# A change to a kernel

A Trainium2 kernel in raw Bass. Each change is traced through the code before it is run; then its result is given, and at the end why.

## The inputs

From the reference program:

~~~python
D_MODEL = 1024
BATCH = 1
SEQ = 256
DEPTH = 2
CONV_WIDTH = 512
CONV_K = 3
SSM_WIDTH = 512
SSM_GROUP = 16
SSM_GROUPS = SSM_WIDTH // SSM_GROUP
SSM_STATE = 64
DT_MIN = 0.001
DT_MAX = 0.1
ATTN_HEADS = 8
HEAD_DIM = 64
ATTN_WIDTH = ATTN_HEADS * HEAD_DIM
IDX_HEADS = 4
IDX_DIM = 64
TOPK_MAX = 256
Q_BLOCK = 128
ROPE_THETA = 10000.0
N_BRANCH = 3
D_FF_DENSE = 2816
N_EXPERTS = 8
TOP_K_EXPERTS = 2
D_FF_EXPERT = 3584
N_DENSE_LAYERS = (DEPTH + 1) // 2
N_MOE_LAYERS = DEPTH // 2
EPS = 1e-6
IN_SIZES = (CONV_WIDTH, CONV_WIDTH, CONV_WIDTH, SSM_WIDTH, ATTN_WIDTH, HEAD_DIM, HEAD_DIM,
            IDX_HEADS * IDX_DIM, IDX_DIM, IDX_HEADS, N_BRANCH * D_MODEL)
IN_COLS = sum(IN_SIZES)
kernel_name = "hybrid_conv_s5_dsa_moe_block"
~~~

The reference program's inputs, by name, type and shape:

~~~text
x: float32 [1, 256, 1024]
ln1_g: float32 [2, 1024]
w_in: float32 [2, 1024, 6084]
conv_w: float32 [2, 3, 512]
ssm_lam_re: float32 [2, 32, 64]
ssm_lam_im: float32 [2, 32, 64]
ssm_log_dt: float32 [2, 32]
ssm_b_re: float32 [2, 32, 64, 16]
ssm_b_im: float32 [2, 32, 64, 16]
ssm_c_re: float32 [2, 32, 16, 64]
ssm_c_im: float32 [2, 32, 16, 64]
ssm_d: float32 [2, 512]
ssm_w_glu: float32 [2, 512, 512]
q_norm_g: float32 [2, 64]
k_norm_g: float32 [2, 64]
w_out_a: float32 [2, 512, 1024]
w_out_b: float32 [2, 512, 1024]
w_out_c: float32 [2, 512, 1024]
w_o: float32 [2, 1024, 1024]
ln2_g: float32 [2, 1024]
ffn_w1: float32 [1, 1024, 2816]
ffn_w3: float32 [1, 1024, 2816]
ffn_w2: float32 [1, 2816, 1024]
router_w: float32 [1, 1024, 8]
moe_w1: float32 [1, 8, 1024, 3584]
moe_w3: float32 [1, 8, 1024, 3584]
moe_w2: float32 [1, 8, 3584, 1024]
~~~

## The kernel

This version passes the check below. Parts that the changes do not touch are left out, as marked.

~~~python
from contextlib import ExitStack
import numpy as np
import concourse.bass as bass
from concourse import mybir
ALU = mybir.AluOpType
ACT = mybir.ActivationFunctionType
F32 = mybir.dt.float32
F32R = mybir.dt.float32r
I32 = mybir.dt.int32
AX_X = mybir.AxisListType.X
P = 128
D = 1024
SEQ = 256
BLOCKS = SEQ // P
DEPTH = 2
KD = D // P
CONV = 512
SSM = 512
CT = CONV // P
GROUP = 16
STATE = 64
SCHUNKS = (SSM // GROUP) * STATE // P
HEADS = 8
HD = 64
# ... lines 25 to 33 left out
HALF = 512
# ... lines 35 to 38 left out
DENSE_STRIPES = FF_DENSE // DENSE_W
MOE_STRIPES = FF_EXPERT // HALF
MIX_CHUNKS = 35
DENSE_CHUNKS = 3 * DENSE_STRIPES
# ... lines 43 to 52 left out
PAR_LRE, PAR_LIM, PAR_LDT = 0, SCHUNKS, 2 * SCHUNKS
PAR_CW = 3 * SCHUNKS
PAR_D = PAR_CW + 3 * CT
PAR_GAIN = PAR_D + CT
PAR_CRE = PAR_GAIN + 10 * HD
PAR_CIM = PAR_CRE + SCHUNKS * 32
PAR_B = PAR_CIM + SCHUNKS * 32
PAR_W = PAR_B + CT * 2 * P
MAGIC = 12582912.0
PIO2 = (1.5703125, 4.837512969970703e-4, 7.54978995489188216e-8)
def mixer_stream(w_in, w_out_a, w_out_b, w_out_c, w_glu, w_o, layer):
    wi = w_in[layer].rearrange("(k p) n -> p k n", p=P)
    stripe = lambda col, width: [(wi[:, 4 * h:4 * h + 4, col:col + width], (4, width)) for h in range(2)]
# ... lines 66 to 75 left out
class Chain:
    def __init__(self, eng, sem):
        self.eng, self.sem, self.n = eng, sem, 0
    def step(self, ins):
        ins.then_inc(self.sem, 1)
        self.n += 1
    def join(self):
        self.eng.wait_ge(self.sem, self.n)
    def then(self, ins):
# ... lines 85 to 91 stand in the diff
        def sem(name):
            return ctx.enter_context(nc.semaphore(name))
        ps = ctx.enter_context(nc.psum_tensor("ps", [P, 8, HALF], F32))
# ... lines 95 to 99 left out
        hT_hi = sb("hT_hi", [P, KD, SEQ], F32R)
        hT_lo = sb("hT_lo", [P, KD, SEQ], F32R)
# ... lines 102 to 110 left out
        yac_hi = sb("yac_hi", [P, CT, SEQ], F32R, mix)
        yac_lo = sb("yac_lo", [P, CT, SEQ], F32R, mix)
        su = sb("su", [P, CT, SEQ], F32, mix)
        u_t = sb("u_t", [P, CT, SEQ], F32, mix)
        v_t = sb("v_t", [P, CT, SEQ + 2], F32, mix)
        par_sb = sb("par_sb", [P, PAR_W], F32, mix)
        qkT = sb("qkT", [P, 8, SEQ], F32, mix)
# ... lines 118 to 127 left out
        trig = sb("trig", [P, 32, SCHUNKS], F32, mix)
        pow_b = sb("pow_b", [P, 2, 16, SCHUNKS], F32, mix)
        pow_a = sb("pow_a", [P, 2, 16, SCHUNKS], F32, mix)
        table = sb("table", [P, 2, 2, SEQ], F32, mix)
        pool_t = sb("pool_t", [P, 2, SEQ], F32, mix)
        state = sb("state", [P, 2, SEQ], F32, mix)
        with ExitStack() as overlay:
            turn = sb("turn", [P, 2, 4, SEQ], F32, overlay)
# ... lines 136 to 138 left out
        gain_row = gate[:, 0, :]
# ... lines 140 to 169 left out
        names = """x_loaded consts rope_loaded gain_loaded par_loaded ss_done var_done std_done h_done hT_ps
            hT_hi_done hT_lo_done x_added out_stored zero_done
            su_copied q_copied kv_copied u_copied v_made conv_done ya_hi_done ya_lo_done
            gate_done gated mixed_done mixT_ps mixT_hi_done mixT_lo_done
# ... lines 174 to 180 stand in the diff
            pick_done gather_ps xg_hi_done xg_lo_done pickT_ps pickT_done y_hi_done y_lo_done scatter_ps acc_done
            final_done""".split()
        S = {n: sem(n) for n in names}
        block = ctx.enter_context(nc.Block())
        streams = [mixer_stream(w_in, w_out_a, w_out_b, w_out_c, w_glu, w_o, layer) for layer in range(DEPTH)]
        def slot_view(buf, n, shape):
            k, w = shape
            return buf[:, n % (RAW if buf is raw else SPLIT), 0:k * w].rearrange("p (k n) -> p k n", k=k)
# ... lines 189 to 193 left out
        def split_lo(dve, n, seen=None, width=CHUNK):
            dve.wait_ge(hi_done, n + 1 if seen is None else seen)
            dve.tensor_tensor(w_lo[:, n % SPLIT, 0:width], raw[:, n % RAW, 0:width],
# ... lines 197 to 202 stand in the diff
        @block.sync
        def _(sp):
            sp.dma_start(x_tok[:, :, :], x[0].rearrange("(b p) d -> p b d", p=P)).then_inc(S["x_loaded"], 16)
            def load(n, src, dst):
                if n >= RAW:
                    sp.wait_ge(lo_done, n - RAW + 1)
                sp.dma_start(dst, src).then_inc(raw_full[n % RAW], 16)
# ... lines 210 to 220 left out
            def dense():
# ... lines 222 to 232 left out
                last = n + DENSE_CHUNKS - 1
# ... lines 234 to 279 left out
        def _(pe):
# ... lines 281 to 285 left out
            def columns(n, bank, k0, nk, width, first, last, seen=None):
                pe.wait_ge(lo_done, n + 1 if seen is None else seen)
# ... lines 288 to 294 left out
            def channels(n, bank, k0, x_hi, x_lo, first, last):
                pe.wait_ge(lo_done, n + 1)
                for k in range(4):
                    for c in range(CT):
                        dst = ps[:, bank + c // 2, (c % 2) * SEQ:(c % 2 + 1) * SEQ]
# ... lines 300 to 307 left out
            def rows(n, k0, x_hi, x_lo, first, last, bank=0, blocks=BLOCKS, seen=None):
                pe.wait_ge(lo_done, n + 1 if seen is None else seen)
# ... lines 310 to 328 left out
            def bu(layer, j):
                if j == 0:
                    pe.wait_ge(S["su_copied"], layer + 1)
                    pe.wait_ge(S["par_loaded"], 16 * (layer + 1))
                else:
                    pe.wait_ge(S["turned"], 16 * layer + j)
# ... lines 335 to 340 left out
                mm.then_inc(S["bu_ps"], 1)
            def y_of(layer, j):
                pe.wait_ge(S["rotated"], SCHUNKS * layer + j + 1)
# ... lines 344 to 573 left out
            def experts(rnd):
# ... lines 575 to 612 left out
                def scatter(e):
# ... lines 614 to 616 left out
                    for b in range(BLOCKS):
                        for half in range(2):
                            dst = ps[:, 2 + half if b == 0 else 6 + half, :]
# ... lines 620 to 685 left out
        def _(act):
            act.dma_start(rope_sb[:, :, :, :], rope).then_inc(S["rope_loaded"], 16)
            def norm(i):
                if i == 0:
                    act.wait_ge(S["x_loaded"], 16)
                else:
                    act.wait_ge(S["x_added"], i)
                for b in range(BLOCKS):
                    act.activation(h_tok[:, b, :], x_tok[:, b, :], ACT.Square,
                                   accum_out=norm_ss[:, 0, b:b + 1]).then_inc(S["ss_done"], 1)
                act.wait_ge(S["var_done"], i + 1)
                act.activation(norm_ss[:, 2, :], norm_ss[:, 1, :], ACT.Sqrt).then_inc(S["std_done"], 1)
# ... lines 698 to 710 left out
            def softmax_exp(layer, i):
                n, keys = 4 * layer + i, (i // 2 + 1) * P
                act.wait_ge(S["shifted"], n + 1)
                for h in range(4):
                    ins = act.activation(probs[:, h, 0:keys], probs[:, h, 0:keys], ACT.Exp,
# ... lines 716 to 728 left out
                               ps[:, 6, 0:2 * P].rearrange("p (a n) -> p a n", a=2), ACT.Copy)\
                   .then_inc(S["yc_hi_done"], 1)
            def copy_qkT(layer, half):
# ... lines 732 to 747 stand in the diff
                sp(4)
                act.wait_ge(used, c0 + C_SU + 2)
                act.activation(flat(su[:, :, :]), banks(0, 2), ACT.Copy).then_inc(S["su_copied"], 1)
# ... lines 751 to 759 left out
                dst = h_tok
                for to, at, width in ((8, 0, 1), (9, 0, 1), (10, 2, IDX_HEADS), (14, 6, 1), (15, 6, 1)):
                    act.activation(dst[:, :, to * HD:(to + width) * HD], kv[:, :, at * HD:(at + width) * HD],
# ... lines 763 to 814 left out
                act.wait_ge(S["rotated"], SCHUNKS * (layer + 1))
# ... lines 816 to 836 left out
            def dense():
# ... lines 838 to 840 left out
                norm(1)
                split_hi(act, n + 2)
                turned_hi(1, S["hT_ps"], 0, S["hT_hi_done"])
# ... lines 844 to 850 stand in the diff
                        split_hi(act, m, t)
                        silu(2 * t + h + 1, n + 3 + 3 * h + 6 * t)
                        split_hi(act, m + 1, t)
                        split_hi(act, m + 2, t)
                        hidden_hi(2 * t + h + 1, 2)
                last = n + 5 + 6 * ((DENSE_STRIPES - 3) // 2)
                i = DENSE_STRIPES - 2
                split_hi(act, last)
                silu(i, last - 2 + 0)
                split_hi(act, last + 1)
                split_hi(act, last + 2)
                hidden_hi(i, 2)
                split_hi(act, last + 3)
                silu(i + 1, last + 1)
                hidden_hi(i + 1, 2)
            def route():
                norm(3)
# ... lines 868 to 871 left out
                act.activation(flat(rt[:, 2]), flat(rt[:, 1]), ACT.Exp).then_inc(S["exp_r"], 1)
            def experts(rnd):
# ... lines 874 to 886 left out
                def expert(e, last):
# ... lines 888 to 912 left out
                    act.wait_ge(used, n0 + (6 if last else 8) + 6 * (turns + t))
# ... lines 914 to 938 left out
        def _(dve):
            own = Chain(dve, dve_step)
            def norm(i, gains):
                dve.wait_ge(S["ss_done"], BLOCKS * (i + 1))
                dve.tensor_scalar(norm_ss[:, 1, :], norm_ss[:, 0, :], 1.0 / D, EPS, ALU.mult, ALU.add)\
                   .then_inc(S["var_done"], 1)
                dve.wait_ge(S["std_done"], i + 1)
                own.then(dve.reciprocal(norm_ss[:, 3, :], norm_ss[:, 2, :]))
                dve.wait_ge(S["gain_loaded"], 16 * (i + 1))
                for b in range(BLOCKS):
                    dve.scalar_tensor_tensor(h_tok[:, b, :], x_tok[:, b, :], norm_ss[:, 3, b:b + 1], gains,
                                             ALU.mult, ALU.mult).then_inc(S["h_done"], 1)
            def turned_lo(i, ready, bank, done):
                for q in range(4):
                    dve.wait_ge(ready, 4 * i + q + 1)
                    dve.tensor_tensor(flat(hT_lo[:, 2 * q:2 * q + 2, :]), ps[:, bank + q, :],
                                      flat(hT_hi[:, 2 * q:2 * q + 2, :]).bitcast(F32), ALU.subtract).then_inc(done, 1)
# ... lines 956 to 962 stand in the diff
                cos, sin = table[:, j % 2, 0, :], table[:, j % 2, 1, :]
                re, im = ps[:, 4, 0:SEQ], ps[:, 4, SEQ:2 * SEQ]
                own.step(dve.tensor_tensor(t[:, 0, :], re, cos, ALU.mult))
                own.step(dve.tensor_tensor(t[:, 1, :], im, sin, ALU.mult))
                own.step(dve.tensor_tensor(t[:, 2, :], im, cos, ALU.mult))
                dve.tensor_tensor(t[:, 3, :], re, sin, ALU.mult).then_inc(S["turned"], 1)
                own.join()
                own.step(dve.tensor_tensor(t[:, 0, :], t[:, 0, :], t[:, 1, :], ALU.add))
                dve.wait_ge(S["turned"], n + 1)
                own.step(dve.tensor_tensor(t[:, 2, :], t[:, 2, :], t[:, 3, :], ALU.subtract))
                own.join()
                mag = trig[:, 3, j:j + 1].broadcast_to([P, SEQ])
                dve.tensor_tensor_scan(t[:, 1, :], mag, t[:, 0, :], 0.0, ALU.mult, ALU.add).then_inc(S["scanned"], 1)
                dve.tensor_tensor_scan(t[:, 3, :], mag, t[:, 2, :], 0.0, ALU.mult, ALU.add).then_inc(S["scanned"], 1)
            def add_skip(layer, c):
                dve.wait_ge(S["y_ps"], SCHUNKS * layer + 4 * c + 4)
                at = (c % 2) * SEQ
                dve.scalar_tensor_tensor(su[:, c, :], su[:, c, :], par_sb[:, PAR_D + c:PAR_D + c + 1],
                                         ps[:, 5, at:at + SEQ], ALU.mult, ALU.add).then_inc(S["skip_done"], 1)
            def conv(layer):
                u2 = u_t
                for tap in range(3):
                    for c in range(CT):
                        w = par_sb[:, PAR_CW + tap * CT + c:PAR_CW + tap * CT + c + 1]
                        v = v_t[:, c, tap:tap + SEQ]
                        if tap == 0:
                            own.step(dve.tensor_scalar(u2[:, c, :], v, w, None, ALU.mult))
# ... lines 990 to 1040 left out
            def shift(layer, i):
# ... lines 1042 to 1044 left out
                dst = probs[:, :, 0:keys]
# ... lines 1046 to 1051 left out
                own.then(dve.tensor_reduce(rowinv[:, :], dst, AX_X, ALU.max))
                dve.tensor_scalar(rowmax[:, :], rowinv[:, :], -1.0, None, ALU.mult).then_inc(S["shifted"], 1)
            def normalise(layer, i):
                n, keys = 4 * layer + i, (i // 2 + 1) * P
                dve.wait_ge(S["exp_done"], 4 * (n + 1))
                own.then(dve.reciprocal(rowinv[:, :], rowsum[:, :]))
                dst = probs[:, :, 0:keys]
                dve.tensor_tensor(dst, dst, rowinv[:, :].unsqueeze(2).broadcast_to([P, 4, keys]), ALU.mult)\
                   .then_inc(S["prob_done"], 1)
            def yc_lo(layer, i):
# ... lines 1062 to 1064 left out
                dve.tensor_tensor(yac_lo[:, 2 * g:2 * g + 2, at], ps[:, 6, 0:2 * P].rearrange("p (a n) -> p a n", a=2),
                                  yac_hi[:, 2 * g:2 * g + 2, at].bitcast(F32), ALU.subtract).then_inc(S["yc_lo_done"], 1)
            def merge(layer, branch, c):
# ... lines 1068 to 1075 left out
                if branch == 2:
                    dve.wait_ge(S["mixed_done"], 2 * layer + 1)
                dve.tensor_tensor(flat(mixed[:, :, :]), flat(mixed[:, :, :]), flat(gate[:, :, :]), ALU.add)\
# ... lines 1079 to 1098 stand in the diff
                turn_j(1)
                chunk(7)
                turn_j(2)
                chunk(8)
                turn_j(3)
                chunk(9)
                dve.wait_ge(S["sq_done"], layer + 1)
                own.then(dve.tensor_reduce(qk_ss[:, 2, :, :], gate_sq, AX_X, ALU.add))
                dve.tensor_scalar(qk_ss[:, 0, :, :], qk_ss[:, 2, :, :], 1.0 / HD, EPS, ALU.mult, ALU.add)\
                   .then_inc(S["qk_ss_done"], 1)
                chunk(10)
                turn_j(4)
                dve.wait_ge(S["qk_std_done"], layer + 1)
                dve.reciprocal(qk_ss[:, 2, :, :], qk_ss[:, 1, :, :]).then_inc(S["qk_inv_done"], 1)
                chunk(11)
                add_skip(layer, 0)
                turn_j(5)
                chunk(12)
                own.then(dve.memset(v_t[:, :, 0:2], 0.0))
                dve.wait_ge(used, c0 + C_AC + 2)
                dve.wait_ge(S["u_copied"], layer + 1)
                dve.tensor_tensor(v_t[:, :, 2:SEQ + 2], u_t[:, :, :],
                                  banks(0, 2).rearrange("p (c n) -> p c n", c=CT), ALU.mult).then_inc(S["v_made"], 1)
                chunk(13)
# ... lines 1123 to 1191 left out
            def times_up(sil_seen, w3_used, turned, width=HALF):
                dve.wait_ge(S["sil_done"], sil_seen)
                dve.wait_ge(used, w3_used)
                if turned is not None:
                    dve.wait_ge(S["hidT_ps"], turned)
                dve.tensor_tensor(hid[:, 0:width], sil[:, 0:width], ps[:, 1, 0:width], ALU.mult)\
                   .then_inc(S["hid_done"], 1)
            def hidden_lo(seen, bank):
                dve.wait_ge(S["hidT_hi_done"], seen)
                dve.tensor_tensor(hidT_lo[:, :], ps[:, bank, :], hidT_hi[:, :].bitcast(F32), ALU.subtract)\
                   .then_inc(S["hidT_lo_done"], 1)
            def dense():
# ... lines 1204 to 1206 left out
                norm(1, gain_ff[:, :])
# ... lines 1208 to 1210 left out
                split_lo(dve, n + 3)
                split_lo(dve, n + 4)
                times_up(1, n + 2, None)
# ... lines 1214 to 1219 stand in the diff
                    i_at = [dve.snap(2 * t + k) for k in range(1, 4)]
                    for h in range(2):
                        m = n + 7 + 3 * h
# ... lines 1223 to 1236 left out
            def route():
                norm(3, gain_ff[:, :])
                dve.wait_ge(S["hT_hi_done"], 16)
                turned_lo(3, S["hT_ps"], 0, S["hT_lo_done"])
                for b in range(BLOCKS):
                    dve.wait_ge(S["h_hi_done"], b + 1)
                    dve.tensor_tensor(h_lo[:, b, :], h_tok[:, b, :], h_hi[:, b, :].bitcast(F32), ALU.subtract)\
# ... lines 1244 to 1281 left out
            def pick_slots(e, rnd):
                for b in range(BLOCKS):
                    dve.tensor_scalar(pick[:, b, :], slot_id[:, rnd, :], slot_of[:, b, bass.ds(e, 1)], None,
                                      ALU.is_equal).then_inc(S["pick_done"], 1)
            def experts(rnd):
# ... lines 1287 to 1310 left out
                def add_to_x(e):
# ... lines 1312 to 1314 left out
                    for b in range(BLOCKS):
                        for half in range(2):
                            dst = x_tok[:, b, half * HALF:(half + 1) * HALF]
# ... lines 1318 to 1320 left out
                def expert(e, last):
# ... lines 1322 to 1345 left out
                    turned, y_used = value(dve, i + t + 1), value(dve, n0 + 8 + 6 * (turns + t))
# ... lines 1347 to 1382 left out
        def _(pool):
            own = Chain(pool, pool_step)
            def constants():
                for t in (ident, upper, causal):
                    own.step(pool.memset(t[:, :], 1.0 if t is upper else 0.0))
                pool.memset(ones[:, :], 1.0).then_inc(S["consts"], 1)
                pool.memset(zero_r[:, :].bitcast(F32), 0.0).then_inc(S["consts"], 1)
                own.join()
# ... lines 1391 to 1396 left out
            def load_gain(i, dst):
                pool.dma_start(dst, gains[i].partition_broadcast(P)).then_inc(S["gain_loaded"], 16)
            def tt(o, a, b, op):
                own.then(pool.tensor_tensor(o, a, b, op))
# ... lines 1401 to 1504 stand in the diff
                s1, s2 = (pool_t[:, i, :].rearrange("p (a b) -> p a b", a=16) for i in range(2))
                own.step(pool.tensor_tensor(s1, a_r, b_r, ALU.mult))
                own.then(pool.tensor_tensor(s2, a_i, b_i, ALU.mult))
                pool.tensor_tensor(cos, s1, s2, ALU.subtract).then_inc(S["table_done"], 1)
                pool.wait_ge(S["table_done"], 2 * n + 1)
                own.step(pool.tensor_tensor(s1, a_r, b_i, ALU.mult))
# ... lines 1511 to 1519 stand in the diff
                cos, sin = table[:, j % 2, 0, :], table[:, j % 2, 1, :]
                own.step(pool.tensor_tensor(pool_t[:, 0, :], g_re, cos, ALU.mult))
                own.then(pool.tensor_tensor(pool_t[:, 1, :], g_im, sin, ALU.mult))
                own.then(pool.tensor_tensor(state[:, 0, :], pool_t[:, 0, :], pool_t[:, 1, :], ALU.subtract))
                own.step(pool.tensor_tensor(pool_t[:, 0, :], g_re, sin, ALU.mult))
                own.then(pool.tensor_tensor(pool_t[:, 1, :], g_im, cos, ALU.mult))
                pool.tensor_tensor(state[:, 1, :], pool_t[:, 0, :], pool_t[:, 1, :], ALU.add).then_inc(S["rotated"], 1)
# ... lines 1527 to 1533 left out
            def norm_and_rope(layer):
                pool.wait_ge(S["qk_inv_done"], layer + 1)
                heads = qk[:, :, 0:10, :]
                tt(heads, heads, qk_ss[:, 2, :, :].unsqueeze(3).broadcast_to([P, BLOCKS, 10, HD]), ALU.mult)
                gain = par_sb[:, PAR_GAIN:PAR_GAIN + 10 * HD].unsqueeze(1).broadcast_to([P, BLOCKS, 10 * HD])
                part = h_tok[:, :, 0:10 * HD]
                tt(part, part, gain, ALU.mult)
                if layer == 0:
                    pool.wait_ge(S["rope_loaded"], 16)
                for b in range(BLOCKS):
                    xv = h_tok[:, b, :].rearrange("p (h i d) -> p h i d", i=2, d=32)
                    tv = gate[:, b, :].rearrange("p (h i d) -> p h i d", i=2, d=32)
                    for i in range(2):
                        sin = rope_sb[:, b, 1 + i, :].unsqueeze(1).broadcast_to([P, 16, 32])
                        own.step(pool.tensor_tensor(tv[:, :, i, :], xv[:, :, 1 - i, :], sin, ALU.mult))
                    own.join()
                    cos = rope_sb[:, b, 0:1, :].broadcast_to([P, 32, 32])
                    x3 = h_tok[:, b, :].rearrange("p (h d) -> p h d", d=32)
                    tt(x3, x3, cos, ALU.mult)
# ... lines 1553 to 1560 stand in the diff
                    if j == 4:
# ... lines 1562 to 1580 stand in the diff
            pool.wait_ge(S["mixed_done"], 4)
            load_gain(3, gain_ff[:, :])
            pool.wait_ge(S["x_added"], 3)
            pool.dma_start(router_sb[:, :, :], router_w[0].rearrange("(k p) e -> p k e", p=P))\
                .then_inc(S["router_loaded"], 16)
            pool.dma_start(slot_id[:, :, :], slot_ids.rearrange("p (r s) -> p r s", r=2)).then_inc(S["slots_loaded"], 16)
def rope_rows():
    pos = np.arange(SEQ, dtype=np.float32)
    inv = np.float32(10000.0) ** (-np.arange(HD // 2, dtype=np.float32) / np.float32(HD // 2))
    ang = (pos[:, None] * inv[None, :].astype(np.float32)).astype(np.float32)
    t = np.stack([np.cos(ang), -np.sin(ang), np.sin(ang)], 1).astype(np.float32)
    return np.ascontiguousarray(t.reshape(BLOCKS, P, 3, HD // 2).transpose(1, 0, 2, 3))
def small_parameters(i):
    groups = SSM // GROUP
    out = np.zeros((DEPTH, P, PAR_W), np.float32)
    states = lambda a: a.reshape(DEPTH, SCHUNKS, P).transpose(0, 2, 1)
    out[:, :, PAR_LRE:PAR_LRE + SCHUNKS] = states(i["ssm_lam_re"])
    out[:, :, PAR_LIM:PAR_LIM + SCHUNKS] = states(i["ssm_lam_im"])
    out[:, :, PAR_LDT:PAR_LDT + SCHUNKS] = states(np.repeat(i["ssm_log_dt"][:, :, None], STATE, 2))
    out[:, :, PAR_CW:PAR_CW + 3 * CT] = i["conv_w"].reshape(DEPTH, 3 * CT, P).transpose(0, 2, 1)
    out[:, :, PAR_D:PAR_D + CT] = i["ssm_d"].reshape(DEPTH, CT, P).transpose(0, 2, 1)
    gain = np.concatenate([np.tile(i["q_norm_g"], (1, HEADS)), np.tile(i["k_norm_g"], (1, 2))], 1)
    out[:, :, PAR_GAIN:PAR_GAIN + 10 * HD] = gain[:, None, :]
    c_re = out[:, :, PAR_CRE:PAR_CRE + SCHUNKS * 32].reshape(DEPTH, P, SCHUNKS, 32)
    c_im = np.zeros_like(c_re)
    c_re = np.zeros_like(c_re)
    b = np.zeros((DEPTH, P, CT, 2, P), np.float32)
    for g in range(groups):
# ... lines 1609 to 1611 left out
        c_re[:, rows, j, cols] = i["ssm_c_re"][:, g].transpose(0, 2, 1)
        c_im[:, rows, j, cols] = i["ssm_c_im"][:, g].transpose(0, 2, 1)
# ... lines 1614 to 1616 left out
    out[:, :, PAR_CRE:PAR_CRE + SCHUNKS * 32] = c_re.reshape(DEPTH, P, -1)
    out[:, :, PAR_CIM:PAR_CIM + SCHUNKS * 32] = c_im.reshape(DEPTH, P, -1)
    out[:, :, PAR_B:PAR_W] = b.reshape(DEPTH, P, -1)
    return out
def kernel(**inputs):
    import concourse.bacc as bacc
    from concourse.bass_utils import run_bass_kernel_spmd
    i = {name: np.asarray(a) for name, a in inputs.items()}
    slots = np.broadcast_to(np.arange(2 * P, dtype=np.float32), (P, 2 * P))
    arrays = {
        "x": i["x"], "gains": np.stack([i["ln1_g"], i["ln2_g"]], 1).reshape(2 * DEPTH, D), "w_in": i["w_in"],
        "par": small_parameters(i), "w_glu": i["ssm_w_glu"], "w_out_a": i["w_out_a"], "w_out_b": i["w_out_b"],
        "w_out_c": i["w_out_c"], "w_o": i["w_o"], "rope": rope_rows(), "slot_ids": slots, "ffn_w1": i["ffn_w1"],
        "ffn_w3": i["ffn_w3"], "ffn_w2": i["ffn_w2"], "router_w": i["router_w"], "moe_w1": i["moe_w1"],
        "moe_w3": i["moe_w3"], "moe_w2": i["moe_w2"],
    }
    arrays = {name: np.ascontiguousarray(a) for name, a in arrays.items()}
# ... lines 1634 to 1639 stand in the diff
~~~

## The check

Each version is built for the chip and then run in the instruction-level simulator with its race detector on. The run must end, and the outputs must be finite and agree with the reference within bounds. A version can fail by a data race, a semaphore race, a deadlock, NaN or inf, wrong values, a read of memory that it has not written, or a refusal by the build. The simulator fills memory that was never written with NaN and refuses most reads of bytes that still belong to an earlier tile.

## Change 1, to the kernel above

~~~diff
--- before.py
+++ after.py
@@ -85,7 +85,7 @@
         self.step(ins)
         self.join()
 def trunk(nc, x, gains, w_in, par, w_glu, w_out_a, w_out_b, w_out_c, w_o, rope, slot_ids, ffn_w1, ffn_w3, ffn_w2,
-          router_w, moe_w1, moe_w3, moe_w2, out):
+          router_w, moe_w1, moe_w3, moe_w2, table_store, out):
     with ExitStack() as ctx:
         def sb(name, shape, dt=F32, scope=ctx):
             return scope.enter_context(nc.sbuf_tensor(name, shape, dt))
@@ -174,7 +174,7 @@
             sq_done qk_ss_done qk_std_done qk_inv_done rope_done qkT_ps qkT_copied
             idx_ps scored bias_ready logit_ps logit_read shifted exp_done prob_done pT_ps pT_copied
             o_ps yc_hi_done yc_lo_done
-            dt_exp lrdt_done mag_exp den_done den_inv coef_done table_done table_used bu_ps turned
+            dt_exp lrdt_done mag_exp den_done den_inv powers_done table_done table_stored table_loaded bu_ps turned
             scanned rotated y_ps skip_done gelu_done yg_hi_done yg_lo_done glu_sig yb_made yb_hi_done yb_lo_done
             sil_done hid_done hidT_ps hidT_hi_done hidT_lo_done ff_out
             router_loaded slots_loaded h_hi_done h_lo_done logits_ps exp_r picked rank_ps slots_done most_done top_r
@@ -197,6 +197,157 @@
                               w_hi[:, n % SPLIT, 0:width].bitcast(F32), ALU.subtract).then_inc(lo_done, 1)
         def value(eng, v):
             return v if isinstance(v, int) else eng.snap(v)
+        def trig_row(i, count=1):
+            return trig[:, i, :] if count == 1 else trig[:, i:i + count, :]
+        (LR, DT, LRDT, MAG, K, R, R2, SN, CS, M, M2, CQ, SQ, T1, T2, SIN, COS, NR, NI, DEN, INV, CRE, CIM,
+         ANG) = range(24)
+        W_ROWS, SQ_ROWS = (24, 26), 28
+        def ops(eng, own):
+            def tt(o, a, b, op):
+                own.step(eng.tensor_tensor(o, a, b, op))
+            def ts(o, a, c1, op1, c2=None, op2=None):
+                own.step(eng.tensor_scalar(o, a, c1, c2, op1, op2) if op2 is not None else
+                         eng.tensor_scalar(o, a, c1, None, op1))
+            return tt, ts
+        def s5_rates(eng, own, layer):
+            tt, ts = ops(eng, own)
+            li = par_sb[:, PAR_LIM:PAR_LIM + SCHUNKS]
+            eng.wait_ge(S["par_loaded"], 16 * (layer + 1))
+            ts(trig_row(LR), par_sb[:, PAR_LRE:PAR_LRE + SCHUNKS], -1e-4, ALU.min)
+            tt(trig_row(T2), li, li, ALU.mult)
+            own.join()
+            tt(trig_row(T1), trig_row(LR), trig_row(LR), ALU.mult)
+            own.join()
+            eng.tensor_tensor(trig_row(DEN), trig_row(T1), trig_row(T2), ALU.add).then_inc(S["den_done"], 1)
+            eng.wait_ge(S["dt_exp"], layer + 1)
+            eng.tensor_tensor(trig_row(LRDT), trig_row(LR), trig_row(DT), ALU.mult).then_inc(S["lrdt_done"], 1)
+        def s5_angles(eng, own, layer):
+            tt, ts = ops(eng, own)
+            k, r, r2, sn, cs, m, m2, cq, sq, t1, t2, sin, cos, ang = (
+                trig_row(i) for i in (K, R, R2, SN, CS, M, M2, CQ, SQ, T1, T2, SIN, COS, ANG))
+            li = par_sb[:, PAR_LIM:PAR_LIM + SCHUNKS]
+            tt(ang, li, trig_row(DT), ALU.mult)
+            own.join()
+            ts(k, ang, 2.0 / float(np.pi), ALU.mult)
+            own.join()
+            ts(k, k, MAGIC, ALU.add)
+            own.join()
+            ts(k, k, -MAGIC, ALU.add)
+            own.join()
+            ts(t1, k, -PIO2[0], ALU.mult)
+            ts(t2, k, -PIO2[1], ALU.mult)
+            ts(sq, k, -PIO2[2], ALU.mult)
+            ts(m, k, 0.25, ALU.mult)
+            own.join()
+            tt(r, ang, t1, ALU.add)
+            ts(m, m, MAGIC, ALU.add)
+            own.join()
+            tt(r, r, t2, ALU.add)
+            ts(m, m, -MAGIC, ALU.add, -4.0, ALU.mult)
+            own.join()
+            tt(r, r, sq, ALU.add)
+            tt(m, m, k, ALU.add)
+            own.join()
+            tt(r2, r, r, ALU.mult)
+            tt(m2, m, m, ALU.mult)
+            own.join()
+            ts(sn, r2, 1.0 / 362880, ALU.mult, -1.0 / 5040, ALU.add)
+            ts(cs, r2, -1.0 / 3628800, ALU.mult, 1.0 / 40320, ALU.add)
+            ts(cq, m2, 0.0, ALU.is_equal)
+            ts(t1, m2, 4.0, ALU.is_equal)
+            ts(sq, m2, 1.0, ALU.is_equal)
+            own.join()
+            tt(cq, cq, t1, ALU.subtract)
+            tt(sq, sq, m, ALU.mult)
+            for c_sin, c_cos in ((1.0 / 120, -1.0 / 720), (-1.0 / 6, 1.0 / 24), (1.0, -0.5)):
+                tt(sn, sn, r2, ALU.mult)
+                tt(cs, cs, r2, ALU.mult)
+                own.join()
+                ts(sn, sn, c_sin, ALU.add)
+                ts(cs, cs, c_cos, ALU.add)
+                own.join()
+            tt(sn, sn, r, ALU.mult)
+            tt(cs, cs, r2, ALU.mult)
+            own.join()
+            ts(cs, cs, 1.0, ALU.add)
+            own.join()
+            tt(t1, cs, cq, ALU.mult)
+            tt(t2, sn, sq, ALU.mult)
+            tt(m, sn, cq, ALU.mult)
+            tt(m2, cs, sq, ALU.mult)
+            own.join()
+            tt(cos, t1, t2, ALU.subtract)
+            tt(sin, m, m2, ALU.add)
+            own.join()
+        def s5_powers(eng, own):
+            tt, ts = ops(eng, own)
+            for dst in (pow_b, pow_a):
+                own.step(eng.memset(dst[:, 0, 0, :], 1.0))
+                own.step(eng.memset(dst[:, 1, 0, :], 0.0))
+            own.join()
+            w_re, w_im = trig_row(COS), trig_row(SIN)
+            for level in range(8):
+                dst, n = (pow_b, pow_a)[level // 4], 1 << (level % 4)
+                a = dst[:, :, 0:n, :]
+                by_re, by_im = (turn[:, i, :, :].rearrange("p a t -> p (a t)")[:, 0:2 * n * SCHUNKS]
+                                .rearrange("p (c n j) -> p c n j", c=2, n=n) for i in range(2))
+                wide = lambda w: w.unsqueeze(1).unsqueeze(1).broadcast_to([P, 2, n, SCHUNKS])
+                sq_re, sq_im = trig_row(SQ_ROWS), trig_row(SQ_ROWS + 1)
+                to = W_ROWS[level % 2]
+                tt(by_re, a, wide(w_re), ALU.mult)
+                tt(by_im, a, wide(w_im), ALU.mult)
+                tt(sq_re, w_re, w_re, ALU.mult)
+                tt(sq_im, w_im, w_im, ALU.mult)
+                tt(trig_row(to + 1), w_re, w_im, ALU.mult)
+                own.join()
+                tt(dst[:, 0, n:2 * n, :], by_re[:, 0], by_im[:, 1], ALU.subtract)
+                tt(trig_row(to), sq_re, sq_im, ALU.subtract)
+                ts(trig_row(to + 1), trig_row(to + 1), 2.0, ALU.mult)
+                last = eng.tensor_tensor(dst[:, 1, n:2 * n, :], by_re[:, 1], by_im[:, 0], ALU.add)
+                if level < 7:
+                    own.step(last)
+                else:
+                    last.then_inc(S["powers_done"], 1)
+                own.join()
+                w_re, w_im = trig_row(to), trig_row(to + 1)
+        def s5_fold(eng, own, layer):
+            tt, ts = ops(eng, own)
+            lr, mag, nr, ni, t1, t2, m, m2, cre, cim, inv = (
+                trig_row(i) for i in (LR, MAG, NR, NI, T1, T2, M, M2, CRE, CIM, INV))
+            li = par_sb[:, PAR_LIM:PAR_LIM + SCHUNKS]
+            eng.wait_ge(S["mag_exp"], layer + 1)
+            tt(nr, mag, trig_row(COS), ALU.mult)
+            tt(ni, mag, trig_row(SIN), ALU.mult)
+            own.join()
+            ts(nr, nr, -1.0, ALU.add)
+            own.join()
+            tt(t1, nr, lr, ALU.mult)
+            tt(t2, ni, li, ALU.mult)
+            tt(m, ni, lr, ALU.mult)
+            tt(m2, nr, li, ALU.mult)
+            own.join()
+            tt(cre, t1, t2, ALU.add)
+            tt(cim, m, m2, ALU.subtract)
+            own.join()
+            eng.wait_ge(S["den_inv"], layer + 1)
+            tt(cre, cre, inv, ALU.mult)
+            tt(cim, cim, inv, ALU.mult)
+            own.join()
+            c_re, c_im = (par_sb[:, o:o + SCHUNKS * 32].rearrange("p (j c) -> p j c", c=32)
+                          for o in (PAR_CRE, PAR_CIM))
+            ta, tb, tc, td = (turn[:, i // 2, 2 * (i % 2):2 * (i % 2) + 2, :].rearrange("p a (j c) -> p (a j) c", c=32)
+                              for i in range(4))
+            kr, ki = (v.unsqueeze(2).broadcast_to([P, SCHUNKS, 32]) for v in (cre, cim))
+            tt(ta, c_re, kr, ALU.mult)
+            tt(tb, c_im, ki, ALU.mult)
+            tt(tc, c_re, ki, ALU.mult)
+            tt(td, c_im, kr, ALU.mult)
+            own.join()
+            tt(c_re, ta, tb, ALU.subtract)
+            tt(c_im, td, tc, ALU.add)
+            own.join()
+            ts(c_im, c_im, -1.0, ALU.mult)
+            own.join()
         def mix_width(layer, c):
             k, w = streams[layer][c][1]
             return k * w
@@ -732,16 +883,25 @@
                 act.wait_ge(S["qkT_ps"], 2 * layer + half + 1)
                 act.activation(flat(qkT[:, 4 * half:4 * half + 4, :]), banks(6, 2), ACT.Copy)\
                    .then_inc(S["qkT_copied"], 1)
+            def step_sizes(layer):
+                act.wait_ge(S["par_loaded"], 16 * (layer + 1))
+                act.activation(trig_row(DT), par_sb[:, PAR_LDT:PAR_LDT + SCHUNKS], ACT.Exp).then_inc(S["dt_exp"], 1)
+            def decays(layer):
+                act.wait_ge(S["lrdt_done"], layer + 1)
+                act.activation(trig_row(MAG), trig_row(LRDT), ACT.Exp).then_inc(S["mag_exp"], 1)
             def mixer(layer):
                 c0 = MIX0[layer]
                 sp = lambda c: split_hi(act, c0 + c, width=mix_width(layer, c))
-                act.wait_ge(S["par_loaded"], 16 * (layer + 1))
-                act.activation(trig[:, 1, :], par_sb[:, PAR_LDT:PAR_LDT + SCHUNKS], ACT.Exp).then_inc(S["dt_exp"], 1)
-                act.wait_ge(S["lrdt_done"], layer + 1)
-                act.activation(trig[:, 3, :], trig[:, 2, :], ACT.Exp).then_inc(S["mag_exp"], 1)
-                sp(0)
-                norm(2 * layer)
-                sp(1)
+                if layer == 0:
+                    norm(0)
+                    step_sizes(0)
+                    sp(0)
+                    sp(1)
+                    decays(0)
+                else:
+                    sp(0)
+                    norm(2 * layer)
+                    sp(1)
                 sp(2)
                 turned_hi(2 * layer, S["hT_ps"], 0, S["hT_hi_done"])
                 sp(3)
@@ -844,7 +1004,9 @@
                 split_hi(act, n + 3)
                 silu(0, n + 1)
                 split_hi(act, n + 4)
+                step_sizes(1)
                 hidden_hi(0, 2)
+                decays(1)
                 with act.Fori(0, (DENSE_STRIPES - 3) // 2) as t:
                     for h in range(2):
                         m = n + 5 + 3 * h
@@ -956,7 +1118,10 @@
             def rotate_in(layer, j):
                 n = SCHUNKS * layer + j
                 dve.wait_ge(S["bu_ps"], n + 1)
-                dve.wait_ge(S["table_done"], 2 * (n + 1))
+                if layer == 0:
+                    dve.wait_ge(S["table_done"], 2 * (j + 1))
+                else:
+                    dve.wait_ge(S["table_loaded"], 16 * (j + 1))
                 if n >= 2:
                     dve.wait_ge(S["rotated"], n - 1)
                 t = turn[:, j % 2]
@@ -1079,20 +1244,33 @@
                    .then_inc(S["mixed_done"], 1)
             def sub_hi(dst, whole, hi, done):
                 dve.tensor_tensor(dst, whole, hi.bitcast(F32), ALU.subtract).then_inc(done, 1)
+            def invert_den(layer):
+                dve.wait_ge(S["den_done"], layer + 1)
+                dve.reciprocal(trig_row(INV), trig_row(DEN)).then_inc(S["den_inv"], 1)
             def mixer(layer):
                 c0 = MIX0[layer]
                 chunk = lambda c: split_lo(dve, c0 + c, width=mix_width(layer, c))
                 turn_j = lambda j: rotate_in(layer, j)
-                dve.wait_ge(S["den_done"], layer + 1)
-                dve.reciprocal(trig[:, 20, :], trig[:, 19, :]).then_inc(S["den_inv"], 1)
-                chunk(0)
-                norm(2 * layer, gain_row)
+                if layer == 0:
+                    norm(0, gain_row)
+                    s5_rates(dve, own, 0)
+                    invert_den(0)
+                    chunk(0)
+                else:
+                    chunk(0)
+                    norm(2 * layer, gain_row)
                 chunk(1)
                 chunk(2)
                 dve.wait_ge(S["hT_hi_done"], 4 * (2 * layer + 1))
                 turned_lo(2 * layer, S["hT_ps"], 0, S["hT_lo_done"])
+                if layer == 0:
+                    s5_angles(dve, own, 0)
+                    s5_powers(dve, own)
+                    dve.wait_ge(S["powers_done"], 1)
                 chunk(3)
                 chunk(4)
+                if layer == 0:
+                    s5_fold(dve, own, 0)
                 chunk(5)
                 turn_j(0)
                 chunk(6)
@@ -1214,6 +1392,7 @@
                 split_lo(dve, n + 5)
                 hidden_lo(1, 2)
                 split_lo(dve, n + 6)
+                invert_den(1)
                 with dve.Fori(0, (DENSE_STRIPES - 3) // 2) as t:
                     hi_at = [dve.snap(n + 7 + k + 1 + 6 * t) for k in range(6)]
                     w3_at = [dve.snap(n + 4 + 3 * h + 6 * t) for h in range(2)]
@@ -1401,104 +1580,12 @@
             def ts(o, a, c1, op1, c2=None, op2=None):
                 own.then(pool.tensor_scalar(o, a, c1, c2, op1, op2) if op2 is not None else
                          pool.tensor_scalar(o, a, c1, None, op1))
-            def discretise(layer):
-                lr, dt, lrdt, mag, k, r, r2, sn, cs, m, m2, cq, sq, t1, t2, sin, cos, nr, ni, den, inv, cre, cim, ang\
-                    = (trig[:, i, :] for i in range(24))
-                li = par_sb[:, PAR_LIM:PAR_LIM + SCHUNKS]
-                ts(lr, par_sb[:, PAR_LRE:PAR_LRE + SCHUNKS], -1e-4, ALU.min)
-                pool.wait_ge(S["dt_exp"], layer + 1)
-                pool.tensor_tensor(lrdt, lr, dt, ALU.mult).then_inc(S["lrdt_done"], 1)
-                tt(t1, lr, lr, ALU.mult)
-                tt(t2, li, li, ALU.mult)
-                pool.tensor_tensor(den, t1, t2, ALU.add).then_inc(S["den_done"], 1)
-                tt(ang, li, dt, ALU.mult)
-                ts(k, ang, 2.0 / float(np.pi), ALU.mult)
-                ts(k, k, MAGIC, ALU.add)
-                ts(k, k, -MAGIC, ALU.add)
-                ts(t1, k, -PIO2[0], ALU.mult)
-                tt(r, ang, t1, ALU.add)
-                for part in PIO2[1:]:
-                    ts(t1, k, -part, ALU.mult)
-                    tt(r, r, t1, ALU.add)
-                tt(r2, r, r, ALU.mult)
-                ts(sn, r2, 1.0 / 362880, ALU.mult, -1.0 / 5040, ALU.add)
-                for c in (1.0 / 120, -1.0 / 6, 1.0):
-                    tt(sn, sn, r2, ALU.mult)
-                    ts(sn, sn, c, ALU.add)
-                tt(sn, sn, r, ALU.mult)
-                ts(cs, r2, -1.0 / 3628800, ALU.mult, 1.0 / 40320, ALU.add)
-                for c in (-1.0 / 720, 1.0 / 24, -0.5, 1.0):
-                    tt(cs, cs, r2, ALU.mult)
-                    ts(cs, cs, c, ALU.add)
-                ts(m, k, 0.25, ALU.mult)
-                ts(m, m, MAGIC, ALU.add)
-                ts(m, m, -MAGIC, ALU.add, -4.0, ALU.mult)
-                tt(m, m, k, ALU.add)
-                tt(m2, m, m, ALU.mult)
-                ts(cq, m2, 0.0, ALU.is_equal)
-                ts(t1, m2, 4.0, ALU.is_equal)
-                tt(cq, cq, t1, ALU.subtract)
-                ts(sq, m2, 1.0, ALU.is_equal)
-                tt(sq, sq, m, ALU.mult)
-                tt(t1, cs, cq, ALU.mult)
-                tt(t2, sn, sq, ALU.mult)
-                tt(cos, t1, t2, ALU.subtract)
-                tt(t1, sn, cq, ALU.mult)
-                tt(t2, cs, sq, ALU.mult)
-                tt(sin, t1, t2, ALU.add)
-                pool.wait_ge(S["mag_exp"], layer + 1)
-                tt(nr, mag, cos, ALU.mult)
-                ts(nr, nr, -1.0, ALU.add)
-                tt(ni, mag, sin, ALU.mult)
-                tt(t1, nr, lr, ALU.mult)
-                tt(t2, ni, li, ALU.mult)
-                tt(cre, t1, t2, ALU.add)
-                tt(t1, ni, lr, ALU.mult)
-                tt(t2, nr, li, ALU.mult)
-                tt(cim, t1, t2, ALU.subtract)
-                pool.wait_ge(S["den_inv"], layer + 1)
-                tt(cre, cre, inv, ALU.mult)
-                tt(cim, cim, inv, ALU.mult)
-                c_re, c_im = (par_sb[:, o:o + SCHUNKS * 32].rearrange("p (j c) -> p j c", c=32)
-                              for o in (PAR_CRE, PAR_CIM))
-                ta, tb = (table[:, i, :, :].rearrange("p a (j c) -> p (a j) c", c=32) for i in range(2))
-                tc = pool_t[:, :, :].rearrange("p a (j c) -> p (a j) c", c=32)
-                kr, ki = (v.unsqueeze(2).broadcast_to([P, SCHUNKS, 32]) for v in (cre, cim))
-                tt(ta, c_re, kr, ALU.mult)
-                tt(tb, c_im, ki, ALU.mult)
-                tt(tc, c_re, ki, ALU.mult)
-                tt(c_im, c_im, kr, ALU.mult)
-                tt(c_re, ta, tb, ALU.subtract)
-                tt(c_im, c_im, tc, ALU.add)
-                ts(c_im, c_im, -1.0, ALU.mult)
-                powers(pow_b, cos, sin, t1, t2, nr, ni)
-                powers(pow_a, cos, sin, t1, t2, nr, ni)
-            def powers(dst, wr, wi, t1, t2, nr, ni):
-                own.step(pool.memset(dst[:, 0, 0, :], 1.0))
-                own.then(pool.memset(dst[:, 1, 0, :], 0.0))
-                n = 1
-                while n < 16:
-                    a_r, a_i = dst[:, 0, 0:n, :], dst[:, 1, 0:n, :]
-                    b_r, b_i = dst[:, 0, n:2 * n, :], dst[:, 1, n:2 * n, :]
-                    w_r, w_i = (w.unsqueeze(1).broadcast_to([P, n, SCHUNKS]) for w in (wr, wi))
-                    s1 = pool_t[:, 0, 0:n * SCHUNKS].rearrange("p (n j) -> p n j", n=n)
-                    s2 = pool_t[:, 1, 0:n * SCHUNKS].rearrange("p (n j) -> p n j", n=n)
-                    tt(s1, a_r, w_r, ALU.mult)
-                    tt(s2, a_i, w_i, ALU.mult)
-                    tt(b_r, s1, s2, ALU.subtract)
-                    tt(s1, a_r, w_i, ALU.mult)
-                    tt(s2, a_i, w_r, ALU.mult)
-                    tt(b_i, s1, s2, ALU.add)
-                    tt(t1, wr, wr, ALU.mult)
-                    tt(t2, wi, wi, ALU.mult)
-                    tt(ni, wr, wi, ALU.mult)
-                    tt(wr, t1, t2, ALU.subtract)
-                    ts(wi, ni, 2.0, ALU.mult)
-                    n *= 2
             def make_table(layer, j):
                 n = SCHUNKS * layer + j
-                if n >= 2:
-                    pool.wait_ge(S["turned"], n - 1)
+                if layer == 0 and j >= 2:
+                    pool.wait_ge(S["turned"], j - 1)
+                if layer == 1 and j >= 2:
+                    pool.wait_ge(S["table_stored"], 16 * (j - 1))
                 a_r, a_i = (pow_a[:, i, :, j:j + 1].broadcast_to([P, 16, 16]) for i in range(2))
                 b_r, b_i = (pow_b[:, i, :, j].unsqueeze(1).broadcast_to([P, 16, 16]) for i in range(2))
                 cos, sin = (table[:, j % 2, i, :].rearrange("p (a b) -> p a b", a=16) for i in range(2))
@@ -1511,9 +1598,21 @@
                 own.then(pool.tensor_tensor(s2, a_i, b_r, ALU.mult))
                 pool.tensor_tensor(sin, s1, s2, ALU.add).then_inc(S["table_done"], 1)
                 pool.wait_ge(S["table_done"], 2 * n + 2)
+            def store_table(j):
+                make_table(1, j)
+                pool.dma_start(table_store[j], flat_table(j)).then_inc(S["table_stored"], 16)
+            def load_table(j):
+                pool.wait_ge(S["table_stored"], 16 * SCHUNKS)
+                if j >= 2:
+                    pool.wait_ge(S["turned"], SCHUNKS + j - 1)
+                pool.dma_start(flat_table(j), table_store[j]).then_inc(S["table_loaded"], 16)
+            def flat_table(j):
+                return table[:, j % 2, :, :].rearrange("p a t -> p (a t)")
             def rotate_out(layer, j):
                 n = SCHUNKS * layer + j
                 pool.wait_ge(S["scanned"], 2 * (n + 1))
+                if layer == 1:
+                    pool.wait_ge(S["table_loaded"], 16 * (j + 1))
                 if n >= 1:
                     pool.wait_ge(S["y_ps"], n)
                 g_re, g_im = turn[:, j % 2, 1, :], turn[:, j % 2, 3, :]
@@ -1553,8 +1652,11 @@
                     pool.tensor_tensor(h_tok[:, b, :], h_tok[:, b, :], gate[:, b, :], ALU.add)\
                         .then_inc(S["rope_done"], 1)
             def mixer(layer):
-                make_table(layer, 0)
-                make_table(layer, 1)
+                table_of = load_table if layer else lambda j: make_table(0, j)
+                if layer == 0:
+                    pool.wait_ge(S["powers_done"], 1)
+                    table_of(0)
+                    table_of(1)
                 for j in range(SCHUNKS):
                     if j == 2:
                         square(layer)
@@ -1562,19 +1664,24 @@
                         norm_and_rope(layer)
                     rotate_out(layer, j)
                     if j + 2 < SCHUNKS:
-                        make_table(layer, j + 2)
+                        table_of(j + 2)
             pool.dma_start(par_sb[:, :], par[0]).then_inc(S["par_loaded"], 16)
             load_gain(0, gain_row)
             constants()
-            pool.wait_ge(S["par_loaded"], 16)
-            discretise(0)
             mixer(0)
             pool.wait_ge(S["mixed_done"], 2)
             load_gain(1, gain_ff[:, :])
             pool.wait_ge(S["x_added"], 1)
             pool.dma_start(par_sb[:, :], par[1]).then_inc(S["par_loaded"], 16)
-            pool.wait_ge(S["par_loaded"], 32)
-            discretise(1)
+            s5_rates(pool, own, 1)
+            s5_angles(pool, own, 1)
+            s5_powers(pool, own)
+            pool.wait_ge(S["powers_done"], 2)
+            s5_fold(pool, own, 1)
+            for j in range(SCHUNKS):
+                store_table(j)
+            load_table(0)
+            load_table(1)
             pool.wait_ge(S["x_added"], 2)
             load_gain(2, gain_row)
             mixer(1)
@@ -1634,6 +1741,7 @@
     nc = bacc.Bacc("TRN2", target_bir_lowering=False, num_devices=1)
     args = {name: nc.dram_tensor(name, a.shape, F32, kind="ExternalInput").ap() for name, a in arrays.items()}
     out = nc.dram_tensor("out", (1, SEQ, D), F32, kind="ExternalOutput").ap()
-    trunk(nc, **args, out=out)
+    table_store = nc.dram_tensor("table_store", (SCHUNKS, P, 2 * SEQ), F32, kind="Internal").ap()
+    trunk(nc, **args, table_store=table_store, out=out)
     result = run_bass_kernel_spmd(nc, [arrays], core_ids=[0])
     return result.results[0]["out"]
~~~

### Trace

1. Hunks in order.
- `trunk` gains `table_store`.
- The name list drops `coef_done table_used` and adds `powers_done table_stored table_loaded`.
- New helpers `s5_rates`, `s5_angles`, `s5_powers`, `s5_fold` touch `trig`, `pow_a`, `pow_b`, `par_sb` and, as scratch, `turn`.
- ACT: `step_sizes` and `decays` are split out. Layer 0 runs them after `norm(0)`, layer 1 inside `dense`.
- DVE: `rotate_in` waits on `table_loaded` in layer 1. `invert_den` is new, and layer 0's parameter arithmetic moves to DVE.
- Pool: `discretise` and `powers` are removed; `store_table`, `load_table` and `flat_table` are added. `rotate_out` waits on `table_loaded`, and the mixer picks its table source by layer.
- `kernel`: an Internal DRAM tensor of shape (16, 128, 512).

2. Layer 0 start-up: can it deadlock? ACT runs `norm(0)`, which needs `var_done` from DVE's `norm(0, gain_row)`, the first DVE item. Its gain comes from Pool's second DMA. ACT then runs `step_sizes(0)`, raising `dt_exp` to 1. DVE's `s5_rates` raises `den_done`, waits `dt_exp` >= 1 and raises `lrdt_done`. ACT's `sp(0)`, `sp(1)` stand before `decays(0)`; DVE's `chunk(0)` needs only `sp(0)`. `s5_fold` waits `mag_exp` >= 1, raised before `sp(2)`, and DVE is past `chunk(4)` by then. No cycle appears. The body of `split_hi` is left out.

3. Are the same-engine dependencies in the helpers joined? In `s5_rates`, LR and T2 are joined, then T1 is joined, then DEN reads T1 and T2. In `s5_angles` each batch reads only rows written before the last `own.join()`; `cq` and `sq` are joined inside the first Horner trip before `tt(t1, cs, cq, ...)`. The first write of `ang` reads DT after the engine's own `dt_exp` wait. These orders hold.

4. `s5_powers`: level 0 has n=1 and w=(COS, SIN), to=24. Level 1 has w=rows 24, 25 and to=26. Level 4 switches to `pow_a` with n=1. Level 7 has n=8, w=rows 24, 25, to=26; scratch is 2*8*16=256 floats of the 1024 in `turn[:, i]`. The squaring products land in rows 28 and 29. `wr*wi` goes to row to+1, which is never the current w. Values match the old repeated squaring over the two tables.

5. The last level's imaginary write increments `powers_done` instead of the engine's own step semaphore (`dve_step` in layer 0). Its user DVE waits `powers_done` >= 1, and Pool waits 1, then 2 in layer 1. The real half was issued before it on the FIFO DVE queue. Could Pool see the real half unfinished? The code already takes `turned` on the fourth product as covering the three earlier table reads, though the Trainium skill gives strict FIFO rather than a statement on write visibility here. This stays a small doubt.

6. `s5_fold`: `ta..td` are four [P,2,256] pieces of `turn`, each 512 floats, viewed (16, 32). They do not overlap. c_re and c_im are rewritten after a join, then c_im is negated after a join. PE's `y_of` waits `rotated`, which follows `scanned`, which follows the fold on DVE. Closed by `pe.wait_ge(S["rotated"], SCHUNKS * layer + j + 1)`.

7. Layer 1 preparation during `dense`: Pool waits `x_added` >= 1, then issues the `par[1]` DMA, and `s5_rates(pool, own, 1)` waits `par_loaded` >= 32. ACT's `step_sizes(1)` waits 32 and raises `dt_exp` to 2. Pool raises `lrdt_done` to 2, and `decays(1)` writes MAG. Layer 0's scans read MAG; Pool waited `scanned` >= 32 in its last `rotate_out`, so that write is ordered. DVE's `invert_den(1)` waits `den_done` >= 2, which Pool raises without needing dense. No cycle.

8. Does Pool's scratch in `turn` during dense hit another tensor? `turn` lives in `overlay`, and the tensors placed over it lie in left-out lines. This cannot be settled from the printed code.

9. `store_table`, by count. j=0: `make_table(1, 0)` has no slot wait, `table_done` reaches 34, and DMA 0 is issued from slot 0 (`table_stored` +16). j=1: `make_table(1, 1)` again has no wait on `table_stored`; it fills slot 1 and DMA 1 is issued, same semaphore. j=2: `pool.wait_ge(S["table_stored"], 16 * (j - 1))` is a wait for 16, then slot 0 is overwritten. Is DMA 0 known to be complete at 16? Both DMAs may be in flight, each posting sixteen +1s from engines that finish independently. For instance 10 from DMA 0 and 6 from DMA 1 make 16. The DMA page of the Trainium skill says exactly this: two DMAs in flight on one semaphore can satisfy the earlier's wait with the later's increments, and one queue gives no completion order. Nothing in `make_table(1, 1)` waits on DMA 0. So the wait for 16 can be met by different increments, and the slot-0 write is then unordered with DMA 0's read.

10. A middle trip, j=8, waits 112 with stores 0..7 issued: store 7 may fill in for store 6. The last, j=15, waits 224 with 15 issued, the same. The wait `16 * SCHUNKS` = 256 in `load_table` is sound, because it needs all sixteen DMAs.

11. `load_table(0)` and `load_table(1)` are issued back to back, both on `table_loaded`. Then `rotate_in` with j=0 waits `16 * (j + 1)` = 16, and `rotate_out` the same. This is the second instance: DVE could read slot 0 before load 0 has landed. Later loads repeat it: load 2 is issued while load 1 may be pending. The printed streaming code uses `raw_full[n % RAW]`, one semaphore per slot, and the printed gain and parameter DMAs are separated by waits, so these two are new in kind.

12. Slot reuse on load: `load_table(j + 2)` follows `rotate_out(j)`, whose table reads end in `own.then`, and waits `turned` >= 16+j+1. That covers DVE's read. The flattened view `p a t -> p (a t)` is contiguous 512 floats and matches `table_store[j]`. DMA from Pool, fp32 to fp32, is legal.

13. Weighing: start-up, arithmetic and shapes close. The fault is the shared completion semaphore, with at most two DMAs outstanding and waits for partial totals, met first at `make_table(1, 2)` and again at the first layer 1 `rotate_in`. It exists whatever the timing, as an ambiguous wait; the data race follows from it and is second. The remaining chance of a pass rests on the detector treating DMAs of one issuing queue as ordered. The forecast is a semaphore race on `table_stored`.

Verdict before the run: it fails with a semaphore race (chance of passing: 27 in 100).

### Result

The version failed with a semaphore race.

~~~text
SemaphoreRace: Pool (I-9759) waits for semaphore $167 table_stored >= 16, which can be met by Pool (I-9746) (incremented it to 16) and also by Pool (I-9757) (incremented it to 32): on hardware the wait may pass after either.
~~~

## Trying a fix

Step 9 found this: Pool's wait I-9759 for `table_stored` >= 16 is the one in `make_table(1, 2)`; I-9746 and I-9757 are stores 0 and 1, unordered with each other. Step 11's `table_loaded` has the same slip. Each slot needs its own semaphore, in both directions.

~~~diff
--- before.py
+++ after.py
@@ -175,5 +175,6 @@
             idx_ps scored bias_ready logit_ps logit_read shifted exp_done prob_done pT_ps pT_copied
             o_ps yc_hi_done yc_lo_done
-            dt_exp lrdt_done mag_exp den_done den_inv powers_done table_done table_stored table_loaded bu_ps turned
+            dt_exp lrdt_done mag_exp den_done den_inv powers_done table_done bu_ps turned
+            table_stored_0 table_stored_1 table_loaded_0 table_loaded_1
             scanned rotated y_ps skip_done gelu_done yg_hi_done yg_lo_done glu_sig yb_made yb_hi_done yb_lo_done
             sil_done hid_done hidT_ps hidT_hi_done hidT_lo_done ff_out
@@ -1122,5 +1123,5 @@
                     dve.wait_ge(S["table_done"], 2 * (j + 1))
                 else:
-                    dve.wait_ge(S["table_loaded"], 16 * (j + 1))
+                    dve.wait_ge(S[f"table_loaded_{j % 2}"], 16 * (j // 2 + 1))
                 if n >= 2:
                     dve.wait_ge(S["rotated"], n - 1)
@@ -1586,5 +1587,5 @@
                     pool.wait_ge(S["turned"], j - 1)
                 if layer == 1 and j >= 2:
-                    pool.wait_ge(S["table_stored"], 16 * (j - 1))
+                    pool.wait_ge(S[f"table_stored_{j % 2}"], 16 * (j // 2))
                 a_r, a_i = (pow_a[:, i, :, j:j + 1].broadcast_to([P, 16, 16]) for i in range(2))
                 b_r, b_i = (pow_b[:, i, :, j].unsqueeze(1).broadcast_to([P, 16, 16]) for i in range(2))
@@ -1601,10 +1602,10 @@
             def store_table(j):
                 make_table(1, j)
-                pool.dma_start(table_store[j], flat_table(j)).then_inc(S["table_stored"], 16)
+                pool.dma_start(table_store[j], flat_table(j)).then_inc(S[f"table_stored_{j % 2}"], 16)
             def load_table(j):
-                pool.wait_ge(S["table_stored"], 16 * SCHUNKS)
+                pool.wait_ge(S[f"table_stored_{j % 2}"], 16 * (SCHUNKS // 2))
                 if j >= 2:
                     pool.wait_ge(S["turned"], SCHUNKS + j - 1)
-                pool.dma_start(flat_table(j), table_store[j]).then_inc(S["table_loaded"], 16)
+                pool.dma_start(flat_table(j), table_store[j]).then_inc(S[f"table_loaded_{j % 2}"], 16)
             def flat_table(j):
                 return table[:, j % 2, :, :].rearrange("p a t -> p (a t)")
@@ -1613,5 +1614,5 @@
                 pool.wait_ge(S["scanned"], 2 * (n + 1))
                 if layer == 1:
-                    pool.wait_ge(S["table_loaded"], 16 * (j + 1))
+                    pool.wait_ge(S[f"table_loaded_{j % 2}"], 16 * (j // 2 + 1))
                 if n >= 1:
                     pool.wait_ge(S["y_ps"], n)
~~~

Store j follows the wait for store j - 2, and load j + 2 follows the wait in `rotate_out(j)`, so each semaphore has one DMA in flight. A load waits for 128 on its own slot, which covers both its DRAM source and the last store's read of that slot. Two more semaphores are needed. The chief remaining risk is `turn` as scratch during `dense`, whose overlay lies in left-out lines; a pass is likelier than not. Chance of passing: 80 in 100.

The patched version passed the check.

The run confirms that per-slot semaphores remove the reported race and that the rest of the change passes the check; it was not run on a chip. The patch cures the fault at the cost of two more semaphores: one store or load per slot may still be in flight together. The `table_loaded` edits mend a place that no message reported and no run tested alone. The forecast's worry about `turn` did not materialise in the check.

## Why change 1 failed

The DMA page of the Trainium skill decides it: a DMA's increments come from engines that finish independently, so a count identifies a DMA when no other can add to it. A later increment is harmless if it is ordered after the wait or after the increments counted; store 1 is ordered after neither.

Before the change both layers built the tables in SBUF, with `turned` guarding slot reuse and no DMA involved.

By the page a chip could be harmed too: a stored table could mix rows of two tables. Not run there.

The trace in hindsight. Step 9 decided it, with exactly the pair the message names. Step 10's 112 and 224 and step 11's `table_loaded` case recount correctly.

Step 13 is false in "at most two DMAs outstanding". With step 9's split of 10 and 6, the wait passes with stores 0 and 1 both unfinished, and store 2 may be issued before either ends: three outstanding.

The patched version settles for the checker step 5's doubt about the real half of the powers and step 8's about what overlays `turn`, as the patch alters neither. Step 8 rested on left-out lines, as did the `split_hi` part of step 2.

To carry over. When several DMAs share a semaphore, ask at each wait which of them can still add to the count. A wait for less than the total issued identifies the earlier DMAs only if every later increment is ordered after the wait or after the increments that the wait counts. Where neither holds, give each slot its own semaphore, order the later DMA behind the earlier one's completion, or wait for the total issued.
